# A change to a kernel

A Trainium2 kernel in raw Bass. Each change is traced through the code before it is run; then its result is given, and at the end why.

## The inputs

From the reference program:

~~~python
D_MODEL = 1024
BATCH = 1
SEQ = 256
DEPTH = 1
N_META = 16
RET_HEADS = 8
RET_QK_DIM = 128
RET_V_DIM = 128
RET_CHUNK = 128
ROPE_BASE = 10000.0
LRU_WIDTH = D_MODEL
LRU_BLOCKS = 4
LRU_BLOCK = LRU_WIDTH // LRU_BLOCKS
CONV_WIDTH = 4
LRU_C = 8.0
FFN_HIDDEN = ((8 * D_MODEL // 3 + 255) // 256) * 256
RET_QK = RET_HEADS * RET_QK_DIM
RET_V = RET_HEADS * RET_V_DIM
IN_COLS = 2 * RET_QK + 2 * RET_V + 2 * LRU_WIDTH + 2 * D_MODEL
NORM_EPS = 1e-6
CHUNK = 64
D_MIX = D_MODEL
D_MLSTM = D_MIX // 2
N_MLSTM_HEADS = 4
DH_MLSTM = D_MLSTM // N_MLSTM_HEADS
CONV_W = 4
D_GMLP = D_MIX - D_MLSTM
N_GMLP_GROUPS = 8
DG_GMLP = D_GMLP // N_GMLP_GROUPS
GMLP_BLOCK = 128
D_IN = 4 * D_MLSTM + 2 * N_MLSTM_HEADS + 2 * D_GMLP
N_EXPERT_GROUPS = 4
EXPERTS_PER_GROUP = 8
N_EXPERTS = N_EXPERT_GROUPS * EXPERTS_PER_GROUP
TOP_K = 2
D_FF_EXPERT = 512
MOE_BLOCK = 128
EPS = 1e-6
_drawn_inputs = setup_inputs
def setup_inputs(seed=0):
    out = dict(first_inputs(seed))
    for name, value in second_inputs(seed + 1).items():
        if name != "x":
            out[name + "_2"] = value
    return out
def setup_inputs(seed=0):
    import zlib
    import numpy as np
    out = dict(_drawn_inputs(seed))
    spreads = {}
    factors = {'lru_ba': 64.0,
     'lru_bx': 44.841,
     'b_igate_2': 64.0,
     'g_mlstm_out_2': 12.014,
     'g_gmlp_v_2': 49.28,
     'b_spatial_2': 64.0,
     'g_gmlp_out_2': 11.611,
     'b_router_group_2': 48.812,
     'b_router_expert_2': 24.703,
     'final_g_2': 8.382,
     'ffn_norm_w': 2.741,
     'norm2_g_2': 7.123}
    for name, (base, spread) in spreads.items():
        noise = np.random.default_rng([zlib.crc32(name.encode()), seed]).standard_normal(out[name].shape)
        drawn = base * np.exp(spread * noise) if base else spread * noise
        out[name] = __import__('jax').numpy.asarray(drawn.astype(out[name].dtype))
    for name, factor in factors.items():
        out[name] = (out[name] * factor).astype(out[name].dtype)
    return out
~~~

## The kernel

This version passes the check below. Parts that the changes do not touch are left out, as marked.

~~~python
from contextlib import ExitStack
import numpy as np
import concourse.bass as bass
from concourse import mybir
F32 = mybir.dt.float32
F32R = mybir.dt.float32r
ALU = mybir.AluOpType
ACT = mybir.ActivationFunctionType
AX = mybir.AxisListType
P = 128
D = 1024
KT = D // P
T = 256
NM = 16
TT = T + NM
# ... lines 16 to 24 left out
PAIRS = (20, 16)
RSZ = 2200
# ... lines 27 to 33 stand in the diff
    ang = (np.arange(TT, dtype=f)[:, None] * inv[None, :]).astype(f)
    cos, sin = np.cos(ang).astype(f), np.sin(ang).astype(f)
    cs = np.concatenate([cos, sin], axis=1)
# ... lines 37 to 69 left out
        self.sem, self.n = sem, 0
# ... lines 71 to 73 left out
SPAN = [(0, NM), (NM, P), (NM + P, P)]
NW = 3
N_YN, N_CH, N_FLAG, N_POS = 11, 34, 41, 53
PROJ = [("lru0", (0, 1, 2), (0, 1, 2), "DAD"), ("lru1", (0, 1, 2), (3, 4, 5), "DAD"),
# ... lines 78 to 98 left out
NAMES = [p[0] for p in PROJ]
# ... lines 100 to 118 left out
def build(nc, io, out):
    with ExitStack() as ctx:
        def sb(name, shape, dt=F32):
            return ctx.enter_context(nc.sbuf_tensor(name, shape, dt))
        def sem(name):
            return ctx.enter_context(nc.semaphore(name))
        ring = sb("ring", [P, NS, 4096])
        R = sb("R", [P, NREG, RSZ])
# ... lines 127 to 129 left out
        par = sb("par", [P, 160])
# ... lines 131 to 133 left out
        wr = sb("wr", [P, KT, 36])
        rb = sb("rb", [P, 36])
        bif = sb("bif", [4, 2])
        sml = R[:, 5, 2048:2176]
        c40 = sb("c40", [1, 40])
        psum = [ctx.enter_context(nc.psum_tensor(f"pb{i}", [P, 512], F32)) for i in range(8)]
# ... lines 140 to 147 left out
        wh8, wl8 = sb("wh8", [P, KT, 8], F32R), sb("wl8", [P, KT, 8], F32R)
# ... lines 149 to 157 left out
        X = reg(0, 2048, 2)
        prow = [R[:, 9, 0:128], R[:, 9, 128:256]]
        w_lru = R[:, 6:8, :].rearrange("p a b -> p (a b)")[:, 0:4096].rearrange("p (a g k n) -> p a g k n", a=2, g=4, k=2)
        XS = reg(2, 2048, 2)
# ... lines 162 to 165 left out
        vm = st[0:NM, 2:4, :].rearrange("p a b -> p (a b)")
# ... lines 167 to 176 left out
        gv, fg, fnw = R[:, 8, 896:1408], R[:, 9, 0:1024], R[:, 3, 0:1024]
        wsp = R[:, 1, 1024:2048].rearrange("p (g s) -> p g s", g=8)
        sq = reg(1)[:, 1024:2048].rearrange("p (a b) -> p a b", a=2)
        QK, qkT, cqT = reg(3, 2048, 2), R[:, 4, 0:8 * 259].rearrange("p (a b) -> p a b", a=8), reg(5, 2048, 8)
        VE = R[:, 6, 0:2 * 4 * 132].rearrange("p (t h d) -> p t h d", t=2, h=4)
        SO, UG = reg(7, 1024, 2), R[:, 7, 1024:2048].rearrange("p (a b) -> p a b", a=2)
        VG = reg(1, 1024, 2)
# ... lines 184 to 189 left out
        xT = ext[:, 12288:14336].rearrange("p (k t) -> p k t", k=8)
# ... lines 191 to 195 left out
        def gates2(i):
            return tmpb[:, i - 1, :]
        def prods(i):
            return st[:, i - 1, :]
        col, cuts = {}, []
        for page, names in enumerate((ROWS1, ROWS2)):
            at = 0
            for name, n in names:
                col[name] = page * P + at
                cuts.append((name, page, at, n))
                at += n
        assert [c for c in cuts if c[1] == 0][-1][2] + cuts[len(ROWS1) - 1][3] == P
# ... lines 208 to 215 stand in the diff
        s_ring = [sem(f"d_ring{i}") for i in range(NS + 4)]
        s_part, s_parT, s_lpad, s_spl, s_spa_ = (sem(n) for n in ("par_turned", "par_columns", "lru_pad", "splus", "splus_act"))
        s_sq, s_nv, s_np, s_xs, s_nt, s_nh, s_nl = (sem(n) for n in (
            "squares", "mean", "rstd", "x_scaled", "x_turned", "x_hi", "x_lo"))
        s_hi, s_lo, s_mm = sem("w_hi"), sem("w_lo"), sem("w_products")
        s_ea, s_ev = sem("out_by_act"), sem("out_by_dve")
# ... lines 222 to 224 left out
        s_hs, s_hd, s_ho, s_hc = (sem(n) for n in ("head_scores", "head_decayed", "head_out", "head_copied"))
        s_zt, s_zm, s_zh, s_zl = (sem(n) for n in ("z_turned", "z_product", "z_hi", "z_lo"))
        s_on, s_op, s_og = sem("o_mean"), sem("o_rstd"), sem("o_gated")
        s_gt, s_gh, s_gl = sem("go_turned"), sem("go_hi"), sem("go_lo")
# ... lines 229 to 234 stand in the diff
        s_wt, s_ws = sem("ws_turned"), sem("ws_masked")
        s_ms, s_md, s_me, s_mo, s_my = (sem(n) for n in ("m_scores", "m_weights", "m_exp", "m_out", "m_scaled"))
        s_vs, s_vn, s_vp, s_sp, s_gy = (sem(n) for n in ("vg_squares", "vg_dve", "vg_rstd", "spatial", "gated"))
        s_y, s_yp, s_yt, s_yh, s_yl = (sem(n) for n in ("y_dve", "y_rstd", "y_turned", "y_hi", "y_lo"))
# ... lines 239 to 249 left out
        for i, (_, _, kn, _, n) in enumerate(chunks):
# ... lines 251 to 256 left out
        USED, ACC, OUT = [], {}, {}
        n_mm, n_out, EA, EV = 0, {"A": 0, "D": 0}, [], []
        for p, (name, tiles, banks, by) in enumerate(PROJ):
# ... lines 260 to 274 left out
        def pieces_of(name):
            return PIECES[NAMES.index(name)]
# ... lines 277 to 306 left out
        def cut_view(t, c):
            _, _, kn, n = pieces[c]
            return t[:, c % NW, 0:kn * n].rearrange("p (k n) -> p k n", k=kn)
# ... lines 310 to 363 left out
        def gpsimd(e):
            def power(v, m=P):
                k = v.shape[-1]
                return e.tensor_tensor(v, v, desc[0:m, 37:37 + k], ALU.pow)
# ... lines 368 to 376 left out
            for dst, src in (
# ... lines 378 to 383 left out
                    (bif[:, 0:1], io["b_igate_2"].rearrange("a h -> h a")),
                    (bif[:, 1:2], io["b_fgate_2"].rearrange("a h -> h a"))):
                e.dma_start(dst, src).then_inc(s_c, 16)
            e.wait_ge(s_gm, 16)
# ... lines 388 to 396 stand in the diff
                             (fnw, io["final_norm_w"].rearrange("(a n) -> a n", a=1).partition_broadcast(P)[:, 0, :]),
                             (fg, io["final_g_2"].rearrange("(a n) -> a n", a=1).partition_broadcast(P)[:, 0, :])):
                e.dma_start(dst, src).then_inc(s_c2, 16)
            e.wait_ge(s_f1, 3)
# ... lines 401 to 406 left out
            power(gss).then_inc(s_yp, 1)
            e.wait_ge(s_y, 9)
            power(yss).then_inc(s_yp, 1)
# ... lines 410 to 418 stand in the diff
                    power(sml[:, 110 + i:111 + i]).then_inc(s_lp, 1)
# ... lines 420 to 425 left out
        def tensor(e):
            def turn(o, i, n):
                return e.transpose(o, i, ident[0:n, 0:n])
            def triple(o, x, kk, a, b, h, l, start, stop):
                e.matmul(o, x[0][:, kk, a:b], l, start=start, stop=False)
                e.matmul(o, x[1][:, kk, a:b], h, start=False, stop=False)
                return e.matmul(o, x[0][:, kk, a:b], h, start=False, stop=stop)
            def banks_free(p):
                if EA[p - 2] and p > 1:
                    e.wait_ge(s_ea, EA[p - 2])
                if EV[p - 2] and p > 1:
                    e.wait_ge(s_ev, EV[p - 2])
            def piece(name, c, x, whole):
                p = NAMES.index(name)
                _, tiles, banks, _ = PROJ[p]
                _, k0, kn, n = pieces[c]
                first, last = c == PIECES[p][0], c == PIECES[p][-1]
                h, l = cut_view(wh, c), cut_view(wl, c)
                e.wait_ge(s_lo, c + 1)
                for i, b in zip(tiles, banks):
                    a, m = SPAN[i]
                    a -= 0 if whole else NM
                    for k in range(kn):
                        t = triple(psum[b][0:m, 0:n], x, k0 + k, a, a + m, h[:, k, :], l[:, k, :], first and k == 0,
                                   last and k == kn - 1)
                    if last or i == tiles[-1]:
                        t.then_inc(s_mm, 1)
            def all_pieces(name, x, whole):
# ... lines 454 to 464 stand in the diff
                        at += m
                    t.then_inc(s_nt, 1)
            def turn4(b, src, j0):
                for j in (j0, j0 + 1):
                    for i in range(2):
                        t = turn(psum[b][:, (j - j0) * 256 + i * P:(j - j0) * 256 + (i + 1) * P],
                                 src[:, i, j * P:(j + 1) * P], P)
                return t
            e.wait_ge(s_x, 64)
            e.wait_ge(s_par, 16 * len(cuts))
# ... lines 475 to 481 stand in the diff
                for i in range(3):
                    e.wait_ge(*OUT[f"lru{c}", i])
                for k in range(4 * c, 4 * c + 4):
                    if k >= 2:
                        e.wait_ge(s_lruT, k - 1)
                    at = 0
                    for i in range(3):
                        m = SPAN[i][1]
                        src = (linm if i == 0 else lin[:, i - 1, :])[:, k * P:(k + 1) * P]
# ... lines 491 to 664 left out
            for q, c in enumerate(pieces_of("wo0")):
                piece("wo0", c, UA, False)
                if q == 0:
# ... lines 668 to 676 stand in the diff
                    e.wait_ge(*OUT[f"up{j}", i])
                    for k in range(nk):
                        t = turn(psum[1 + i][:, k * P:(k + 1) * P], prods(i)[:, k * P:(k + 1) * P], P)
                    t.then_inc(s_ft, 1)
            for j in range(7):
                if j < 6:
                    banks_free(NAMES.index(f"g{j}"))
# ... lines 684 to 721 stand in the diff
                for i in (1, 2):
                    e.wait_ge(*OUT[name, i])
# ... lines 724 to 780 left out
            def y_turn(half):
# ... lines 782 to 784 left out
                else:
                    e.wait_ge(s_y, N_YN)
                    e.wait_ge(s_yl, 2)
                for g in range(2):
# ... lines 789 to 800 stand in the diff
                    ws_turn(1)
                if q == 3:
# ... lines 803 to 809 stand in the diff
                    spatial(0)
# ... lines 811 to 817 stand in the diff
                else:
                    m_values(3)
                    y_turn(1)
# ... lines 821 to 839 stand in the diff
            e.wait_ge(s_c3, 32)
# ... lines 841 to 845 left out
            def experts(NQ):
                SEL, SWT, XG, YP, SW, HP, HT = expert_tiles()
# ... lines 848 to 906 left out
                def down(p, more):
                    e.wait_ge(s_ht, p + 1)
                    for n in range(2):
                        m = 6 * p + 4 + n
                        w = chunk_view(m)
                        e.wait_ge(*chunk_here(m))
                        if n:
                            g = p // 4 + 1
                            if more:
                                e.wait_ge(s_xgd, 4 * g + p % 4 + 1)
                            elif p:
                                e.wait_ge(s_ypd, p)
                        for k in range(4):
                            for j in range(2):
                                t = e.matmul(psum[3 - n][64 * j:64 * j + 64, :], HT[:, p % 2, k, 64 * j:64 * j + 64],
# ... lines 922 to 927 stand in the diff
                    if p:
# ... lines 929 to 956 left out
        def expert_tiles():
            SEL = R[:, 3, 0:2048].rearrange("p (z i n) -> p z i n", z=2, i=2)
# ... lines 959 to 965 left out
        def scalar(e):
            Copy = ACT.Copy
            def total(src, dst, m=P, w=D):
                return e.activation(square[0:m, 0:w], src, ACT.Square, accum_out=dst)
            state = [0]
            def hi():
                c = state[0]
                if c == len(pieces):
                    return
                state[0] += 1
                i, k, kn, n = pieces[c]
                if c == PIECES[i][0]:
                    e.wait_ge(*ring_turn(i))
                if c >= NW:
                    e.wait_ge(s_mm, USED[c - NW])
                e.activation(cut_view(wh, c), ring_view(i)[:, k:k + kn, :], Copy).then_inc(s_hi, 1)
# ... lines 982 to 991 stand in the diff
                e.dma_start(prow[page][at:at + n, :], par_rows(name)).then_inc(s_par, 16)
            e.wait_ge(s_x, 64)
            for i in range(3):
                m = SPAN[i][1]
                if i:
# ... lines 997 to 1003 stand in the diff
            e.activation(tmp8, tmp8, ACT.Ln).then_inc(s_spa_, 1)
# ... lines 1005 to 1021 left out
            def rot_copy(n):
                m, i = (NM, 0) if n in (6, 9) else (P, (1, 2, 1, 2, 1, 2, 0, 1, 2, 0)[n])
                c = (0, 0, 1, 1, 0, 0, 0, 1, 1, 1)[n]
                dst, a0 = (qT, SPAN[i][0] - NM) if n < 4 else (kT, SPAN[i][0])
# ... lines 1026 to 1030 left out
            def head_out(h):
# ... lines 1032 to 1035 left out
                for i in range(2):
                    if h:
                        e.wait_ge(s_hc, 3 * h)
                    e.activation(st[:, i, 256:384], psum[b][:, i * P:(i + 1) * P], ACT.Square,
# ... lines 1040 to 1050 stand in the diff
                hi()
            lin_out(0)
# ... lines 1053 to 1167 left out
            for q in range(4):
                hi()
                if q == 0:
                    for g in range(2, 4):
# ... lines 1172 to 1187 stand in the diff
                if j < 6:
                    for q, _ in enumerate(pieces_of(f"g{j}")):
# ... lines 1190 to 1200 stand in the diff
                    for _ in pieces_of(f"dn{j - 1}"):
                        hi()
# ... lines 1203 to 1228 stand in the diff
            e.wait_ge(s_rd, 2)
            e.activation(rows(2), rows(2), ACT.Exp, scale=-1.0).then_inc(s_ra, 1)
# ... lines 1231 to 1233 left out
            hi()
# ... lines 1235 to 1244 stand in the diff
            for i in range(2):
                e.wait_ge(*OUT["vg", i + 1])
                e.wait_ge(*((s_vs, 1) if i else (s_f1a, 4)))
# ... lines 1248 to 1254 left out
            hi()
# ... lines 1256 to 1262 stand in the diff
            hi()
            def y_hi(g, j0, b):
# ... lines 1265 to 1275 stand in the diff
                    y_hi(2, 0, 6)
# ... lines 1277 to 1287 stand in the diff
            e.wait_ge(s_rt_d, 29)
            e.activation(c1[:, 14:16], c1[:, 14:16], ACT.Exp).then_inc(s_rt_a, 1)
            def experts(NQ):
                SEL, SWT, XG, YP, SW, HP, HT = expert_tiles()
# ... lines 1292 to 1340 left out
        def vector(e):
            mult, add, sub = ALU.mult, ALU.add, ALU.subtract
            state = [0]
            def lo():
                c = state[0]
                if c == len(pieces):
                    return
                state[0] += 1
                i, k, kn, n = pieces[c]
                e.wait_ge(s_hi, c + 1)
                e.tensor_tensor(cut_view(wl, c), ring_view(i)[:, k:k + kn, :], cut_view(wh, c), sub).then_inc(s_lo, 1)
            def two(g, dst, src, b, sem_in, sem_out):
                e.wait_ge(sem_in, g + 1)
# ... lines 1354 to 1377 stand in the diff
            e.wait_ge(s_spa_, 1)
# ... lines 1379 to 1613 left out
            for q in range(4):
                lo()
                if q == 0:
                    for g in range(2, 4):
                        two(g, al[:, 2 * g:2 * g + 2, 0:T], ah[:, 2 * g:2 * g + 2, 0:T], (2, 5, 6, 7)[g], s_mh, s_ml)
# ... lines 1619 to 1634 stand in the diff
                if j < 6:
                    for q, _ in enumerate(pieces_of(f"g{j}")):
# ... lines 1637 to 1645 stand in the diff
                    for _ in pieces_of(f"up{j}"):
                        lo()
                    for i in (1, 2):
                        e.wait_ge(s_mm, ACC[f"up{j}", i])
# ... lines 1650 to 1688 stand in the diff
                e.wait_ge(s_qc, k // 2 + 1)
# ... lines 1690 to 1815 left out
            def y_lo(g, j0, b):
# ... lines 1817 to 1823 stand in the diff
            y_lo(1, 6, 5)
            e.wait_ge(*OUT["so", 2])
# ... lines 1826 to 1836 left out
            residual("o20", 0)
# ... lines 1838 to 1845 stand in the diff
            def step(op):
                op.then_inc(s_rt_d, route.up())
                e.wait_ge(s_rt_d, route.n)
            def both(c):
                return c1[:, c:c + 2]
            def wide(c, n):
# ... lines 1852 to 1859 stand in the diff
            d32 = desc[:, 0:32].rearrange("p (a n) -> p a n", a=1).broadcast_to([P, 2, 32])
            step(e.tensor_reduce(both(0), Lg, AX.X, ALU.max))
            step(e.tensor_tensor(G, Lg, wide(0, 4), sub))
# ... lines 1863 to 1925 left out
            def experts(NQ):
                SEL, SWT, XG, YP, SW, HP, HT = expert_tiles()
# ... lines 1928 to 1952 left out
                    e.tensor_scalar(XG[g % 2][:, k, :], psum[b][:, :], pc("norm2_g_2", k), None, mult).then_inc(s_xgd, 1)
# ... lines 1954 to 2026 left out
def kernel(**inputs):
# ... lines 2028 to 2030 left out
    arrays, io = {}, {}
# ... lines 2032 to 2035 left out
    for key, a in arrays.items():
        io[key[3:]] = nc.dram_tensor(key, a.shape, mybir.dt.from_np(a.dtype), kind="ExternalInput").ap()
# ... lines 2038 to 2041 left out
~~~

## The check

Each version is built for the chip and then run in the instruction-level simulator with its race detector on. The run must end, and the outputs must be finite and agree with the reference within bounds. A version can fail by a data race, a semaphore race, a deadlock, NaN or inf, wrong values, a read of memory that it has not written, or a refusal by the build. The simulator fills memory that was never written with NaN and refuses most reads of bytes that still belong to an earlier tile.

## Change 1, to the kernel above

~~~diff
--- before.py
+++ after.py
@@ -27,7 +27,7 @@
 NREG = 10
 ROWS1 = [("mix_norm_w", 8), ("conv_w", 32), ("conv_b", 8), ("lru_ba", 8), ("lru_bx", 8), ("lru_lambda", 8),
          ("ffn_norm_w", 8), ("norm1_g_2", 8), ("conv_qk_2", 32), ("norm2_g_2", 8)]
-ROWS2 = [("b_spatial_2", 8), ("g_mlstm_out_2", 4), ("g_gmlp_out_2", 4)]
+ROWS2 = [("b_spatial_2", 8), ("g_mlstm_out_2", 4), ("g_gmlp_out_2", 4), ("final_norm_w", 8)]
 def tables():
     f = np.float32
     inv = (f(10000.0) ** (-np.arange(0, 128, 2, dtype=f) / f(128))).astype(f)
@@ -208,8 +208,10 @@
         n_page2 = at
         def pc(name, i=0):
             return par[:, col[name] + i:col[name] + i + 1]
+        col["both_norms"] = P + n_page2
         def par_rows(name):
-            src = io[name].rearrange("a b -> (a b)") if len(io[name].shape) == 2 else io[name].rearrange("a b c -> (a b c)")
+            axes = ("a", "a b", "a b c")[len(io[name].shape) - 1]
+            src = io[name].rearrange(f"{axes} -> ({axes})")
             return src.rearrange("(r p) -> r p", p=P)
         s_desc, s_x, s_par, s_lru, s_c, s_dec = (sem(n) for n in ("d_desc", "d_x", "d_par", "d_lru", "d_c", "d_dec"))
         s_spa, s_c2, s_c3, s_out = (sem(n) for n in ("d_spa", "d_c2", "d_c3", "d_out"))
@@ -229,6 +231,7 @@
         s_m, s_mt, s_mh, s_ml = sem("mixed"), sem("mixed_turned"), sem("mixed_hi"), sem("mixed_lo")
         s_ft, s_fh, s_fl, s_h2 = (sem(n) for n in ("hidden_turned", "hidden_hi", "hidden_lo", "residual"))
         s_f1, s_f1a, s_f1p = sem("final_dve"), sem("final_squares"), sem("final_rstd")
+        s_dn, s_xn = sem("down_half"), sem("x_normed")
         s_w8h, s_w8l, s_gif, s_gia = sem("if_hi"), sem("if_lo"), sem("if_products"), sem("if_copied")
         s_qt, s_qc, s_cq, s_cs = sem("qk_turned"), sem("qk_copied"), sem("qk_conv"), sem("qk_silu")
         s_ra, s_rd, s_rc, s_rr = sem("rows_act"), sem("rows_dve"), sem("rows_turned"), sem("rows_columns")
@@ -388,9 +391,8 @@
             e.dma_start(reg(7)[:, 0:H1 * TT], io["dec"]).then_inc(s_dec, 16)
             e.wait_ge(s_on, 1)
             power(sml[:, 48:64]).then_inc(s_op, 1)
-            for i in (1, 2):
-                e.wait_ge(s_nv, 3 + i)
-                power(sml[:, i:i + 1]).then_inc(s_np, 1)
+            e.wait_ge(s_nv, 4)
+            power(sml[:, 1:3]).then_inc(s_np, 1)
             e.dma_start(wsp, io["w_spatial_2"][0].rearrange("g t s -> t g s")).then_inc(s_spa, 16)
             for dst, src in ((neg, io["neg"]), (tri, io["tri"]), (R[0:4, 8, 384:896], io["sel"][0:4, :]),
                              (gv, io["g_gmlp_v_2"].partition_broadcast(P)[:, 0, :]),
@@ -410,9 +412,8 @@
             e.wait_ge(s_y, N_YN)
             e.dma_start(tab, io["place"]).then_inc(s_c3, 16)
             e.dma_start(c40[:, :], io["blocks"]).then_inc(s_c3, 16)
-            for i in (1, 2):
-                e.wait_ge(s_nv, 5 + i)
-                power(sml[:, i:i + 1]).then_inc(s_np, 1)
+            e.wait_ge(s_nv, 5)
+            power(sml[:, 1:3]).then_inc(s_np, 1)
             def experts():
                 for i in range(2):
                     e.wait_ge(s_ln, 3 + 4 * i)
@@ -454,11 +455,11 @@
                 banks_free(NAMES.index(name))
                 for c in pieces_of(name):
                     piece(name, c, x, whole)
-            def norm_turn(r, tiles, scaled):
-                e.wait_ge(s_xs, scaled)
+            def norm_turn():
+                e.wait_ge(s_xs, 3)
                 for k in range(KT):
                     at = 0
-                    for i in tiles:
+                    for i in range(3):
                         m = SPAN[i][1]
                         src = (xsm if i == 0 else XS[:, i - 1, :])[:, k * P:(k + 1) * P]
                         t = turn(psum[k][:, at:at + m], src, m)
@@ -475,7 +476,7 @@
             turn(psum[6][:, 0:128], prow[0][0:P, :], P)
             turn(psum[6][:, 128:128 + n_page2], prow[1][0:n_page2, :], n_page2).then_inc(s_part, 1)
             e.wait_ge(s_parT, 1)
-            norm_turn(0, (0, 1, 2), 3)
+            norm_turn()
             e.wait_ge(s_nl, 8)
             UA, UB = (ah, al), (bh, bl)
             def lin_turn(c):
@@ -668,9 +669,16 @@
                     m_turn(1)
                 if q == 1:
                     e.wait_ge(s_ml, 4)
-            all_pieces("wo1", UA, False)
-            norm_turn(1, (1, 2), 5)
-            e.wait_ge(s_nl, 16)
+            def x_turn(name, j0, banks):
+                for i in (1, 2):
+                    e.wait_ge(*OUT[name, i])
+                turn4(banks[0], X, j0).then_inc(s_nt, 2)
+                turn4(banks[1], X, j0 + 2).then_inc(s_nt, 2)
+            banks_free(NAMES.index("wo1"))
+            for q, c in enumerate(pieces_of("wo1")):
+                piece("wo1", c, UA, False)
+                if q == 2:
+                    x_turn("wo0", 0, (2, 5))
             def hidden_turn(j):
                 nk = (512 if j < 5 else 256) // P
                 for i in (1, 2):
@@ -684,38 +692,60 @@
                     if j:
                         e.wait_ge(*OUT[f"g{j - 1}", 2])
                     for q, c in enumerate(pieces_of(f"g{j}")):
-                        piece(f"g{j}", c, UA, False)
+                        if j == 0:
+                            e.wait_ge(s_nl, (12, 12, 14, 16)[q])
+                        piece(f"g{j}", c, UB, False)
+                        if j == 0 and q == 0:
+                            x_turn("wo1", 4, (6, 7))
                         if j and q == 1:
                             hidden_turn(j - 1)
                 else:
                     hidden_turn(5)
+                def down(q, c, i, n, start, stop):
+                    h, l = cut_view(wh, c), cut_view(wl, c)
+                    return triple(psum[4 + 2 * i + n][:, :], UA, 4 * ((j - 1) % 2) + q, i * P, (i + 1) * P,
+                                  h[:, 0, n * 512:(n + 1) * 512], l[:, 0, n * 512:(n + 1) * 512], start, stop)
                 if j:
                     e.wait_ge(s_fl, 2 * j)
                     cs = pieces_of(f"dn{j - 1}")
+                if 0 < j < 6:
                     for q, c in enumerate(cs):
                         e.wait_ge(s_lo, c + 1)
-                        h, l = cut_view(wh, c), cut_view(wl, c)
                         for i in range(2):
                             for n in range(2):
-                                t = triple(psum[4 + 2 * i + n][:, :], UB, 4 * ((j - 1) % 2) + q, i * P, (i + 1) * P,
-                                           h[:, 0, n * 512:(n + 1) * 512], l[:, 0, n * 512:(n + 1) * 512],
-                                           j == 1 and q == 0, j == 6 and c == cs[-1])
+                                t = down(q, c, i, n, j == 1 and q == 0, False)
                         t.then_inc(s_mm, 1)
+                if j == 6:
+                    e.wait_ge(s_lo, cs[-1] + 1)
+                    for n in range(2):
+                        for q, c in enumerate(cs):
+                            for i in range(2):
+                                t = down(q, c, i, n, False, c == cs[-1])
+                            if n:
+                                t.then_inc(s_mm, 1)
+                        if n == 0:
+                            t.then_inc(s_dn, 1)
                 if j < 6:
                     if j:
                         e.wait_ge(s_fl, 2 * j)
                         e.wait_ge(*OUT[f"up{j - 1}", 2])
                     for c in pieces_of(f"up{j}"):
-                        piece(f"up{j}", c, UA, False)
+                        piece(f"up{j}", c, UB, False)
+            e.wait_ge(s_h2, 2)
+            turn4(2, X, 0).then_inc(s_nt, 2)
+            turn4(6, X, 2).then_inc(s_nt, 2)
             e.wait_ge(s_h2, 4)
-            norm_turn(2, (1, 2), 7)
-            e.wait_ge(s_nl, 24)
-            all_pieces("qk0", UA, False)
-            all_pieces("qk1", UA, False)
+            turn4(5, X, 4).then_inc(s_nt, 2)
+            turn4(7, X, 6).then_inc(s_nt, 2)
+            banks_free(NAMES.index("qk0"))
+            for q, c in enumerate(pieces_of("qk0")):
+                e.wait_ge(s_nl, 18 + 2 * q)
+                piece("qk0", c, UB, False)
+            all_pieces("qk1", UB, False)
             e.wait_ge(s_w8l, 1)
             for i in range(2):
                 for k in range(KT):
-                    t = triple(psum[2][:, 8 * i:8 * i + 8], UA, k, i * P, (i + 1) * P, wh8[:, k, :], wl8[:, k, :], k == 0,
+                    t = triple(psum[2][:, 8 * i:8 * i + 8], UB, k, i * P, (i + 1) * P, wh8[:, k, :], wl8[:, k, :], k == 0,
                                k == KT - 1)
             t.then_inc(s_gif, 1)
             for name in ("qk0", "qk1"):
@@ -789,12 +819,12 @@
                     turn4((2, 5)[g] if half else (6, 7)[g], Y, 4 * half + 2 * g).then_inc(s_yt, 1)
             banks_free(NAMES.index("ug"))
             for q, c in enumerate(pieces_of("ug")):
-                piece("ug", c, UA, False)
+                piece("ug", c, UB, False)
                 if q == 0:
                     gate_rows()
             banks_free(NAMES.index("vg"))
             for q, c in enumerate(pieces_of("vg")):
-                piece("vg", c, UA, False)
+                piece("vg", c, UB, False)
                 if q == 1:
                     ws_turn(0)
                 if q == 2:
@@ -803,7 +833,7 @@
                     rows_turned()
             banks_free(NAMES.index("vm"))
             for q, c in enumerate(pieces_of("vm")):
-                piece("vm", c, UA, False)
+                piece("vm", c, UB, False)
                 if q == 2:
                     m_scores(0)
                 if q == 3:
@@ -811,7 +841,7 @@
                     spatial(1)
             banks_free(NAMES.index("so"))
             for q, c in enumerate(pieces_of("so")):
-                piece("so", c, UA, False)
+                piece("so", c, UB, False)
                 if q < 3:
                     m_values(q)
                     m_scores(q + 1)
@@ -821,19 +851,24 @@
             e.wait_ge(s_yl, 2)
             banks_free(NAMES.index("o20"))
             for q, c in enumerate(pieces_of("o20")):
-                piece("o20", c, UB, False)
+                piece("o20", c, UA, False)
                 if q == 1:
                     y_turn(0)
                     e.wait_ge(s_yl, 4)
-            all_pieces("o21", UB, False)
-            e.wait_ge(s_yl, 4)
-            norm_turn(3, (1, 2), 9)
-            e.wait_ge(s_nh, 32)
+            banks_free(NAMES.index("o21"))
+            for q, c in enumerate(pieces_of("o21")):
+                piece("o21", c, UA, False)
+                if q == 2:
+                    e.wait_ge(s_yl, 4)
+                    x_turn("o20", 0, (2, 5))
+            x_turn("o21", 4, (6, 7))
+            e.wait_ge(s_nh, 28)
             e.wait_ge(s_c, 128)
-            for i in range(2):
-                for k in range(KT):
-                    t = e.matmul(psum[0][:, 64 * i:64 * i + 36], xT[:, k, i * P:(i + 1) * P], wr[:, k, :], start=k == 0,
-                                 stop=k == KT - 1)
+            for k in range(KT):
+                if k >= 4:
+                    e.wait_ge(s_nl, 21 + k)
+                for i in range(2):
+                    t = e.matmul(psum[i][:, 0:36], xT[:, k, i * P:(i + 1) * P], wr[:, k, :], start=k == 0, stop=k == KT - 1)
             t.then_inc(s_lg, 1)
             CH = st[:, 0, :].rearrange("p (a i n) -> p a i n", a=8, i=2)[:, 6]
             e.wait_ge(s_rt_d, N_CH)
@@ -922,6 +957,7 @@
                                              w[:, j, k, :], start=k == 0, stop=k == 3)
                         t.then_inc(s_ch, 1)
                 e.wait_ge(s_rt_d, N_POS)
+                e.wait_ge(s_xn, 2)
                 for p in range(NQ):
                     g = p // 4 + 1
                     more = g < NQ // 4
@@ -982,10 +1018,14 @@
             def two(g, dst, b, sem_in, sem_out):
                 e.wait_ge(sem_in, g % 4 + 1)
                 e.activation(dst, psum[b][:, :].rearrange("p (a b) -> p a b", a=2), Copy).then_inc(sem_out, 1)
-            def norm_hi(r, w, n, scale):
+            def norm_hi():
                 for k in range(KT):
-                    e.wait_ge(s_nt, 8 * r + k + 1)
-                    e.activation(ah[:, k, 0:n] if w is None else w[:, k, :], psum[k][:, 0:n], Copy,
+                    e.wait_ge(s_nt, k + 1)
+                    e.activation(ah[:, k, :], psum[k][:, 0:TT], Copy, scale=pc("mix_norm_w", k)).then_inc(s_nh, 1)
+            def x_hi(r, j0, b, dst, scale):
+                e.wait_ge(s_nt, 8 * r + j0 + 2)
+                for k in (j0, j0 + 1):
+                    e.activation(dst[:, k, :], psum[b][:, (k - j0) * T:(k - j0 + 1) * T], Copy,
                                  scale=pc(scale, k)).then_inc(s_nh, 1)
             e.dma_start(desc, io["desc"]).then_inc(s_desc, 16)
             for name, page, at, n in cuts[0::2]:
@@ -997,7 +1037,7 @@
                     e.wait_ge(s_sq, i)
                 total(xm if i == 0 else X[:, i - 1, :], sml[0:m, i:i + 1], m).then_inc(s_sq, 1)
             e.wait_ge(s_parT, 1)
-            norm_hi(0, None, TT, "mix_norm_w")
+            norm_hi()
             e.wait_ge(s_spl, 1)
             e.activation(tmp8, tmp8, ACT.Exp, scale=-1.0).then_inc(s_spa_, 1)
             e.wait_ge(s_spl, 3)
@@ -1040,11 +1080,12 @@
                                  accum_out=ssq[:, i, h:h + 1]).then_inc(s_hc, 1)
                 e.activation(O[:, :, h * P:(h + 1) * P], psum[b][:, 0:2 * P].rearrange("p (a b) -> p a b", a=2),
                              Copy).then_inc(s_hc, 1)
-            def gate_out(name, dst, c, func):
+            def gate_out(name, dst, c, func, scaled=False):
                 b = PROJ[NAMES.index(name)][2]
                 for i in (1, 2):
                     e.wait_ge(s_mm, ACC[name, i])
-                    e.activation(dst[:, i - 1, c * 512:(c + 1) * 512], psum[b[i - 1]][:, :], func).then_inc(s_ea, 1)
+                    e.activation(dst[:, i - 1, c * 512:(c + 1) * 512], psum[b[i - 1]][:, :], func,
+                                 scale=sml[:, i:i + 1] if scaled else 1.0).then_inc(s_ea, 1)
             for _ in range(NW):
                 hi()
             for q in range(4):
@@ -1172,16 +1213,18 @@
                         two(g, ah[:, 2 * g:2 * g + 2, 0:T], (2, 5, 6, 7)[g], s_mt, s_mh)
             for q in range(4):
                 hi()
+                if q == 2:
+                    x_hi(1, 0, 2, bh, "ffn_norm_w")
+                    x_hi(1, 2, 5, bh, "ffn_norm_w")
             for i in (1, 2):
                 e.wait_ge(*OUT["wo1", i])
                 e.wait_ge(s_sq, 2 + i)
                 total(X[:, i - 1, :], sml[:, i:i + 1]).then_inc(s_sq, 1)
-            norm_hi(1, None, T, "ffn_norm_w")
             def hidden_hi(j):
                 nk = (512 if j < 5 else 256) // P
                 for i in (1, 2):
                     e.wait_ge(s_ft, 2 * j + i)
-                    e.activation(bh[:, 4 * (j % 2):4 * (j % 2) + nk, (i - 1) * P:i * P],
+                    e.activation(ah[:, 4 * (j % 2):4 * (j % 2) + nk, (i - 1) * P:i * P],
                                  psum[1 + i][:, 0:nk * P].rearrange("p (a c) -> p a c", a=nk), Copy).then_inc(s_fh, 1)
             for j in range(7):
                 n = 512 if j < 5 else 256
@@ -1190,11 +1233,16 @@
                         if j and q == 1:
                             hidden_hi(j - 1)
                         hi()
+                        if j == 0 and q == 0:
+                            x_hi(1, 4, 6, bh, "ffn_norm_w")
+                            x_hi(1, 6, 7, bh, "ffn_norm_w")
+                    if j == 0:
+                        e.wait_ge(s_np, 4)
                     for i in (1, 2):
                         e.wait_ge(s_mm, ACC[f"g{j}", i])
                         if j:
                             e.wait_ge(*OUT[f"up{j - 1}", i])
-                        e.activation(gates2(i)[:, 0:n], psum[i - 1][:, 0:n], ACT.Silu).then_inc(s_ea, 1)
+                        e.activation(gates2(i)[:, 0:n], psum[i - 1][:, 0:n], ACT.Silu, scale=sml[:, i:i + 1]).then_inc(s_ea, 1)
                 else:
                     hidden_hi(5)
                 if j:
@@ -1203,26 +1251,33 @@
                 if j < 6:
                     for _ in pieces_of(f"up{j}"):
                         hi()
+            e.wait_ge(s_parT, 2)
+            for j0, b in ((0, 2), (2, 6), (4, 5), (6, 7)):
+                x_hi(2, j0, b, bh, "both_norms")
             for i in range(2):
-                e.wait_ge(s_h2, 2 * i + 2)
+                e.wait_ge(s_h2, 3 + i)
                 e.wait_ge(s_sq, 5)
                 if i:
                     e.wait_ge(s_f1a, 1)
                 total(X[:, i, :], sml[:, 108 + i:109 + i]).then_inc(s_f1a, 1)
-            for i in range(2):
-                e.wait_ge(s_f1, i + 1)
-                e.wait_ge(s_f1a, 2 + i)
-                total(XS[:, i, :], sml[:, 1 + i:2 + i]).then_inc(s_f1a, 1)
-            norm_hi(2, None, T, "norm1_g_2")
             e.wait_ge(s_c, 128)
             e.activation(wh8[:, :, :], wif, Copy).then_inc(s_w8h, 1)
             for c in range(2):
-                for _ in range(4):
+                for q in range(4):
                     hi()
+                    if c == 0 and q == 1:
+                        for i in range(2):
+                            e.wait_ge(s_f1, i + 1)
+                            e.wait_ge(s_f1a, 2 + i)
+                            total(XS[:, i, :], sml[:, 1 + i:2 + i]).then_inc(s_f1a, 1)
+                if c == 0:
+                    e.wait_ge(s_f1, 9)
                 e.wait_ge(s_mm, ACC[f"qk{c}", 1])
-                e.activation(QK[:, 0, c * 512:(c + 1) * 512], psum[3 * c][:, :], Copy).then_inc(s_ea, 1)
+                e.activation(QK[:, 0, c * 512:(c + 1) * 512], psum[3 * c][:, :], Copy, scale=sml[:, 1:2]).then_inc(s_ea, 1)
             e.wait_ge(s_gif, 1)
-            e.activation(sml[:, 112:128], psum[2][:, 0:16], Copy).then_inc(s_gia, 1)
+            for i in range(2):
+                t = e.activation(sml[:, 112 + 8 * i:120 + 8 * i], psum[2][:, 8 * i:8 * i + 8], Copy, scale=sml[:, 1 + i:2 + i])
+            t.then_inc(s_gia, 1)
             for g in range(4):
                 two(g, qkT[:, 2 * g:2 * g + 2, 3:259], (5, 6, 7, 5)[g], s_qt, s_qc)
             hi()
@@ -1235,10 +1290,10 @@
             hi()
             e.wait_ge(s_rd, 9)
             e.activation(rows(0), rows(0), ACT.Exp, scale=-1.0).then_inc(s_ra, 1)
-            gate_out("ug", UG, 0, ACT.Gelu_apprx_tanh)
-            for q in range(4):
-                hi()
-            gate_out("vg", VG, 0, ACT.Gelu_apprx_tanh)
+            gate_out("ug", UG, 0, ACT.Gelu_apprx_tanh, True)
+            for q in range(4):
+                hi()
+            gate_out("vg", VG, 0, ACT.Gelu_apprx_tanh, True)
             hi()
             e.wait_ge(s_cq, 32)
             e.activation(flat(cqT), flat(cqT), ACT.Silu).then_inc(s_cs, 1)
@@ -1256,7 +1311,7 @@
             for i in (1, 2):
                 e.wait_ge(s_mm, ACC["vm", i])
                 e.activation(VE[:, i - 1, :, 0:128], psum[i - 1][:, :].rearrange("p (h d) -> p h d", h=4),
-                             Copy).then_inc(s_ea, 1)
+                             Copy, scale=sml[:, i:i + 1]).then_inc(s_ea, 1)
             for q in range(3):
                 hi()
                 m_exp(q + 1)
@@ -1265,11 +1320,11 @@
                 e.wait_ge(s_yt, g + 1)
                 for j in (j0, j0 + 1):
                     s_ = pc("g_mlstm_out_2", j) if j < 4 else pc("g_gmlp_out_2", j - 4)
-                    t = e.activation(bh[:, j, :], psum[b][:, (j - j0) * 256:(j - j0 + 1) * 256], Copy, scale=s_)
+                    t = e.activation(ah[:, j, 0:T], psum[b][:, (j - j0) * 256:(j - j0 + 1) * 256], Copy, scale=s_)
                 t.then_inc(s_yh, 1)
             y_hi(0, 4, 2)
             y_hi(1, 6, 5)
-            gate_out("so", SO, 0, ACT.Sigmoid)
+            gate_out("so", SO, 0, ACT.Sigmoid, True)
             for q in range(4):
                 hi()
                 if q == 1:
@@ -1277,11 +1332,15 @@
                     y_hi(3, 2, 7)
             for q in range(4):
                 hi()
+            x_hi(3, 0, 2, xT, "norm2_g_2")
+            x_hi(3, 2, 5, xT, "norm2_g_2")
             for i in (1, 2):
                 e.wait_ge(*OUT["o21", i])
                 e.wait_ge(*((s_sq, 6) if i == 2 else (s_vs, 2)))
                 total(X[:, i - 1, :], sml[:, i:i + 1]).then_inc(s_sq, 1)
-            norm_hi(3, xT, T, "norm2_g_2")
+            e.wait_ge(s_np, 5)
+            for i in range(2):
+                e.activation(XS[:, i, :], X[:, i, :], Copy, scale=sml[:, 1 + i:2 + i]).then_inc(s_xn, 1)
             M = st[:, 0, :].rearrange("p (a i n) -> p a i n", a=8, i=2)
             e.wait_ge(s_rt_d, 3)
             e.activation(M[:, 1, :, 0:4], M[:, 0, :, 0:4], ACT.Exp).then_inc(s_rt_a, 1)
@@ -1354,24 +1413,32 @@
                 e.tensor_tensor(dst, psum[b][:, :].rearrange("p (a b) -> p a b", a=2), src, sub).then_inc(sem_out, 1)
             def mean(v, n):
                 return e.tensor_scalar(v, v, 1.0 / n, EPS, mult, add)
-            def norm_lo(r, n, scale):
+            def norm_lo():
                 for k in range(KT):
+                    e.wait_ge(s_nh, k + 1)
+                    e.scalar_tensor_tensor(al[:, k, :], psum[k][:, 0:TT], pc("mix_norm_w", k), ah[:, k, :], mult,
+                                           sub).then_inc(s_nl, 1)
+            def x_lo(r, j0, b, scale):
+                for k in (j0, j0 + 1):
                     e.wait_ge(s_nh, 8 * r + k + 1)
-                    e.scalar_tensor_tensor(al[:, k, 0:n], psum[k][:, 0:n], pc(scale, k), ah[:, k, 0:n], mult,
-                                           sub).then_inc(s_nl, 1)
-            def norm_scale(n, i):
+                    e.scalar_tensor_tensor(bl[:, k, :], psum[b][:, (k - j0) * T:(k - j0 + 1) * T], pc(scale, k), bh[:, k, :],
+                                           mult, sub).then_inc(s_nl, 1)
+            def norm_scale(i):
                 m = SPAN[i][1]
                 v = sml[0:m, i:i + 1]
-                e.wait_ge(s_sq, n)
+                e.wait_ge(s_sq, i + 1)
                 mean(v, D).then_inc(s_nv, 1)
-                e.wait_ge(s_np, n)
+                e.wait_ge(s_np, i + 1)
                 return e.tensor_scalar(xsm if i == 0 else XS[:, i - 1, :], xm if i == 0 else X[:, i - 1, :], v, None, mult)
             e.wait_ge(s_part, 1)
             e.tensor_copy(par[:, 0:128 + n_page2], psum[6][:, 0:128 + n_page2]).then_inc(s_parT, 1)
+            e.wait_ge(s_parT, 1)
+            e.tensor_tensor(par[:, P + n_page2:P + n_page2 + 8], par[:, col["final_norm_w"]:col["final_norm_w"] + 8],
+                            par[:, col["norm1_g_2"]:col["norm1_g_2"] + 8], mult).then_inc(s_parT, 1)
             for i in range(3):
-                norm_scale(i + 1, i).then_inc(s_xs, 1)
+                norm_scale(i).then_inc(s_xs, 1)
             e.wait_ge(s_parT, 1)
-            norm_lo(0, TT, "mix_norm_w")
+            norm_lo()
             e.memset(lruT[:, :, 0:3], 0.0).then_inc(s_lpad, 1)
             lam = par[:, col["lru_lambda"]:col["lru_lambda"] + 8]
             e.scalar_tensor_tensor(tmp8, lam, -1.0, lam, mult, ALU.max).then_inc(s_spl, 1)
@@ -1619,16 +1686,16 @@
             residual("wo0", 0)
             for q in range(4):
                 lo()
+                if q == 2:
+                    x_lo(1, 0, 2, "ffn_norm_w")
+                    x_lo(1, 2, 5, "ffn_norm_w")
             residual("wo1", 1)
-            for i in (1, 2):
-                norm_scale(3 + i, i).then_inc(s_xs, 1)
-            norm_lo(1, T, "ffn_norm_w")
             def hidden_lo(j):
                 nk = (512 if j < 5 else 256) // P
                 for i in (1, 2):
                     at = (slice(None), slice(4 * (j % 2), 4 * (j % 2) + nk), slice((i - 1) * P, i * P))
                     e.wait_ge(s_fh, 2 * j + i)
-                    e.tensor_tensor(bl[at], psum[1 + i][:, 0:nk * P].rearrange("p (a c) -> p a c", a=nk), bh[at],
+                    e.tensor_tensor(al[at], psum[1 + i][:, 0:nk * P].rearrange("p (a c) -> p a c", a=nk), ah[at],
                                     sub).then_inc(s_fl, 1)
             for j in range(7):
                 n = 512 if j < 5 else 256
@@ -1637,9 +1704,14 @@
                         if j and q == 1:
                             hidden_lo(j - 1)
                         lo()
+                        if j == 0 and q == 0:
+                            x_lo(1, 4, 6, "ffn_norm_w")
+                            x_lo(1, 6, 7, "ffn_norm_w")
+                            e.wait_ge(s_sq, 5)
+                            mean(sml[:, 1:3], D).then_inc(s_nv, 1)
                 else:
                     hidden_lo(5)
-                if j:
+                if 0 < j < 6:
                     for _ in pieces_of(f"dn{j - 1}"):
                         lo()
                 if j < 6:
@@ -1650,39 +1722,52 @@
                         e.wait_ge(*OUT[f"g{j}", i])
                         if j:
                             e.wait_ge(s_ft, 2 * (j - 1) + i)
-                        e.tensor_tensor(prods(i)[:, 0:n], gates2(i)[:, 0:n], psum[1 + i][:, 0:n], mult).then_inc(s_ev, 1)
-            e.wait_ge(s_mm, ACC["dn5"])
-            for i in range(2):
-                for c in range(2):
+                        e.scalar_tensor_tensor(prods(i)[:, 0:n], psum[1 + i][:, 0:n], sml[:, i:i + 1], gates2(i)[:, 0:n], mult,
+                                               mult).then_inc(s_ev, 1)
+            for c in range(2):
+                e.wait_ge(*((s_mm, ACC["dn5"]) if c else (s_dn, 1)))
+                for i in range(2):
                     v = X[:, i, c * 512:(c + 1) * 512]
                     e.tensor_tensor(v, v, psum[4 + 2 * i + c][:, :], add).then_inc(s_h2, 1)
-            s1, ss = sml[:, 108:110], sml[:, 1:3]
-            e.wait_ge(s_c2, 96)
-            for i in range(2):
-                e.wait_ge(s_h2, 2 * i + 2)
-                e.tensor_tensor(XS[:, i, :], X[:, i, :], fnw, mult).then_inc(s_f1, 1)
-            e.wait_ge(s_f1a, 2)
-            mean(s1, D).then_inc(s_f1, 1)
-            e.wait_ge(s_f1p, 1)
-            e.wait_ge(s_f1a, 4)
-            e.tensor_tensor(ss, ss, s1, mult).then_inc(s_f1, 1)
-            e.wait_ge(s_f1, 4)
-            e.tensor_tensor(ss, ss, s1, mult).then_inc(s_f1, 1)
-            e.wait_ge(s_f1, 5)
-            mean(ss, D).then_inc(s_f1, 1)
-            for i in range(2):
-                e.tensor_scalar(X[:, i, :], XS[:, i, :], s1[:, i:i + 1], None, mult).then_inc(s_f1, 1)
-            e.wait_ge(s_f1p, 2)
-            for i in range(2):
-                e.tensor_scalar(XS[:, i, :], XS[:, i, :], s1[:, i:i + 1], ss[:, i:i + 1], mult, mult).then_inc(s_xs, 1)
-            norm_lo(2, T, "norm1_g_2")
+            x_lo(2, 0, 2, "both_norms")
+            x_lo(2, 2, 6, "both_norms")
+            lo()
+            x_lo(2, 4, 5, "both_norms")
+            lo()
+            x_lo(2, 6, 7, "both_norms")
             e.wait_ge(s_w8h, 1)
             e.tensor_tensor(wl8[:, :, :], wif, wh8[:, :, :], sub).then_inc(s_w8l, 1)
+            s1, ss = sml[:, 108:110], sml[:, 1:3]
+            def scales(q):
+                if q == 0:
+                    e.wait_ge(s_c2, 96)
+                    for i in range(2):
+                        e.wait_ge(s_h2, 3 + i)
+                        e.tensor_tensor(XS[:, i, :], X[:, i, :], fnw, mult).then_inc(s_f1, 1)
+                    e.wait_ge(s_f1a, 2)
+                    mean(s1, D).then_inc(s_f1, 1)
+                if q == 2:
+                    e.wait_ge(s_f1p, 1)
+                    e.wait_ge(s_f1a, 4)
+                    e.tensor_tensor(ss, ss, s1, mult).then_inc(s_f1, 1)
+                    e.wait_ge(s_f1, 4)
+                    e.tensor_tensor(ss, ss, s1, mult).then_inc(s_f1, 1)
+                    e.wait_ge(s_f1, 5)
+                    mean(ss, D).then_inc(s_f1, 1)
+                    for i in range(2):
+                        e.tensor_scalar(X[:, i, :], XS[:, i, :], s1[:, i:i + 1], None, mult).then_inc(s_f1, 1)
+                if q == 3:
+                    e.wait_ge(s_f1p, 2)
+                    e.tensor_tensor(ss, ss, s1, mult).then_inc(s_f1, 1)
             for c in range(2):
-                for _ in range(4):
+                for q in range(4):
                     lo()
+                    if c == 0:
+                        scales(q)
+                if c == 0:
+                    e.wait_ge(s_f1, 9)
                 e.wait_ge(s_mm, ACC[f"qk{c}", 2])
-                e.tensor_copy(QK[:, 1, c * 512:(c + 1) * 512], psum[1 + 3 * c][:, :]).then_inc(s_ev, 1)
+                e.tensor_scalar(QK[:, 1, c * 512:(c + 1) * 512], psum[1 + 3 * c][:, :], ss[:, 1:2], None, mult).then_inc(s_ev, 1)
             e.memset(qkT[:, :, 0:3], 0.0).then_inc(s_one, 1)
             e.memset(VE[:, :, :, 128:129], 1.0).then_inc(s_one, 1)
             def conv_qk(k):
@@ -1817,7 +1902,7 @@
                 e.wait_ge(s_yh, g + 1)
                 for j in (j0, j0 + 1):
                     s_ = pc("g_mlstm_out_2", j) if j < 4 else pc("g_gmlp_out_2", j - 4)
-                    t = e.scalar_tensor_tensor(bl[:, j, :], psum[b][:, (j - j0) * 256:(j - j0 + 1) * 256], s_, bh[:, j, :],
+                    t = e.scalar_tensor_tensor(al[:, j, 0:T], psum[b][:, (j - j0) * 256:(j - j0 + 1) * 256], s_, ah[:, j, 0:T],
                                                mult, sub)
                 t.then_inc(s_yl, 1)
             y_lo(0, 4, 2)
@@ -1838,8 +1923,13 @@
             for q in range(4):
                 lo()
             residual("o21", 1)
-            for i in (1, 2):
-                norm_scale(5 + i, i).then_inc(s_xs, 1)
+            for j0, b in ((4, 6), (6, 7)):
+                e.wait_ge(s_nt, 24 + j0 + 2)
+                for k in (j0, j0 + 1):
+                    e.tensor_scalar(xT[:, k, :], psum[b][:, (k - j0) * T:(k - j0 + 1) * T], pc("norm2_g_2", k), None,
+                                    mult).then_inc(s_nl, 1)
+            e.wait_ge(s_sq, 7)
+            mean(sml[:, 1:3], D).then_inc(s_nv, 1)
             L = st[:, 1, 0:72].rearrange("p (i n) -> p i n", i=2)
             M = st[:, 0, :].rearrange("p (a i n) -> p a i n", a=8, i=2)
             route = Tally(s_rt_d)
@@ -1852,8 +1942,9 @@
                 return c1[:, c:c + 2].unsqueeze(2).broadcast_to([P, 2, n])
             e.wait_ge(s_c, 128)
             e.wait_ge(s_lg, 1)
-            step(e.tensor_tensor(L[:, :, :], psum[0][:, 0:128].rearrange("p (i n) -> p i n", i=2)[:, :, 0:36],
-                                 rb[:, :].rearrange("p (a n) -> p a n", a=1).broadcast_to([P, 2, 36]), add))
+            e.wait_ge(s_np, 5)
+            e.scalar_tensor_tensor(L[:, 0, :], psum[0][:, 0:36], sml[:, 1:2], rb[:, :], mult, add)
+            step(e.scalar_tensor_tensor(L[:, 1, :], psum[1][:, 0:36], sml[:, 2:3], rb[:, :], mult, add))
             Lg, Le = L[:, :, 0:4], L[:, :, 4:36]
             G, E4 = M[:, 0, :, 0:4], M[:, 1, :, 0:4]
             dg4 = desc[:, 32:36].rearrange("p (a n) -> p a n", a=1).broadcast_to([P, 2, 4])
~~~

### Trace

1. Hunks in order.
- ROWS2 gains `final_norm_w` (8); `both_norms` column; `par_rows` for 1-D.
- New semaphores `s_dn`, `s_xn`.
- gpsimd: one `power(sml[:, 1:3])` per norm, at `s_nv` 4 and 5.
- Tensor: `norm_turn` only for the first norm; `x_turn`/`turn4` turn raw `X` into banks 2,5,6,7, `s_nt` by 2. FFN and second-block projections read UB, hidden and y read UA. `down` for j=6 is split by n.
- Router logits: banks 0 and 1. Experts wait `s_xn`.
- Scalar: `x_hi`, output scales from `sml`, moved totals, `XS` written here.
- Vector: `x_lo`, `both_norms`, two moved `lo()` calls, `scales`, logits scaled.

2. Par page. Page 2 holds 8+4+4+8 = 24 rows. `both_norms` is column 152, so the product writes 152:160, exactly the end of `par` [P, 160]. The PSUM copy covers 128+24 columns, the transpose width. `s_par` is counted by `len(cuts)`. The product waits `s_parT` 1 and raises it to 2; scalar waits 2 before `x_hi(2, ...)`, and vector's use follows `s_nh`. Whether `tmp8` lies in `par` is in omitted lines.

3. `s_nt`, `s_nh`, `s_nl`. First norm: 8 each. Norm 1: `turn4` gives 10, 12, 14, 16; `x_hi` waits 8+j0+2 = 10, 12, 14, 16. Norm 2 gives 18 to 24. Norm 3 gives 26 to 32; scalar adds four to `s_nh` (28), vector adds four to `s_nl` (28) after waits 30 and 32. Tensor waits `s_nh` 28 and `s_nl` 21+k = 25..28. All counts meet.

4. Small counts. `s_nv` is 3, then 4, 5; `s_np` likewise. `s_sq` goes 3 to 5 after wo1, 7 after o21. `s_xs` stops at 3, and the printed later waits on it are gone. `s_f1`: 1, 2 for `XS`, 3 mean, 4 and 5 products, 6 mean, 7 and 8 for `X`, 9 for `ss*s1`; both engines wait 9 before scaling QK. gpsimd's visible wait of 3 still fits.

5. Does wo1 deadlock? With NW = 3 pieces prepared ahead, at q=2 scalar's `hi()` waits for wo1 piece 2, then `x_hi` waits for the turn behind it. Tensor's `x_turn("wo0", ...)` needs only the wo0 residual, already on vector's queue before this loop. Piece 3 was split at q=0. In g0, piece 0 needs `s_nl` 12, already raised by `x_lo(1,0)` and `x_lo(1,2)`; then the wo1 half is turned, and pieces 2 and 3 wait 14 and 16. Vector reaches that `x_lo` after `lo()` for g0 piece 3, which needs only piece 0 used. It advances.

6. Does the end of the FFN deadlock? Both dn5 pieces and qk0 piece 0 are split by the end of the up5 loop. Tensor issues n=0, raises `s_dn`, then the n=1 loop raises `s_mm` once per piece, so two increments as before. Scalar's two `hi()` need those. Vector adds bank 4 and 6, giving `s_h2` 2, then 5 and 7, giving 4. Tensor turns columns 0:512 after 2, the rest after 4. Vector's two omitted `lo()` calls reappear between the `x_lo` calls, so qk0 pieces 1 and 2 are split. Pieces wait 18, 20, 22, 24. No cycle.

7. Banks against writes. Norm 1: banks 2,5,6,7 held m turns, released by `s_ml` 4. Norm 2: bank 2 was last hidden, released by `s_fl` 12; bank 6 was read by `s_h2` 2; 5 and 7 by `s_h2` 4. QK outputs use 0,1,3,4. Norm 3: `s_yl` 4 is awaited before 2,5. Logits use banks 0 and 1 after `OUT["o20", i]`; k now runs outside i, and separate banks keep each `start` from clearing the other's bits. The bank tables for wo and o2 are omitted.

8. Operand buffers. `x_hi(1, ...)` writes bh only after a transpose behind all earlier UB matmuls; the Trainium skill's TensorE page says matmuls complete in program order. Norm 2 rewrites bh after up5. Hidden goes into ah after wo1, y into ah after dn5. bh is now live through `so`; its placement, and whether `xT` overlaps ah, al, wh or wl while o21's piece 3 still runs, are in omitted lines.

9. Same-bank reads. `x_hi` reads bank 2 twice, k=0 and k=1, with an increment after each. `x_lo` for k=0 waits `8 * r + k + 1`, so it may read bank 2 while scalar reads k=1 there. The Trainium skill's PSUM page counts two reads of one bank by ScalarE and VectorE as a collision on the chip. Is it a race here? Both are reads of disjoint or equal data, and neither writes, so no byte changes under either. The check's stated definition of a race includes a bank conflict, so whether read against read is reported remains open. The old norm had one k per bank and avoided this; `y_hi` increments after both.

10. Scales. Gate: scalar waits `s_np` 4, then Silu with `sml[:, i:i+1]`. Vector's up product waits the gate's `OUT`, so it sees the same value. `total(XS, ...)` overwrites `sml[:, 1:3]` after `s_f1`, behind vector's last up product. A per-row rstd commutes with a projection that acts on columns, and column gains are kept in `pc`. For the double norm, raw X times `final_norm_w * norm1_g_2`, scaled by s1 and the second rstd, equals the old value; `ss*s1` gives exactly that. ug, vg, vm, so, gates and both QK halves are scaled.

11. X and XS hazards. `X = XS*s1` comes after vector's `x_lo(2, 6, 7)`, so the raw turns are complete, and after `s_f1a` 4, so totals are complete. `fnw` shares region 3 with QK; QK writes wait `s_f1` 9, after fnw is read. Scalar writes the final `XS` after `s_np` 5 and raises `s_xn` to 2, which tensor awaits before the gather.

12. Logits. The first fused product has no increment; `step` waits the second's. The skill calls VectorE's queue strict FIFO, so the second's completion covers the first. One PSUM input each, fp32 scalars: legal.

13. Weighing. No counted wait falls short, and each visible rewrite of X, XS, bh, ah and the banks has an ordering. The riskiest new access is `x_lo` beside `x_hi` in one bank; `e.wait_ge(s_nh, 8 * r + k + 1)` orders the data but not the bank. If reads against reads are reported, that is the first failure, as a bank conflict. Omitted aliasing of `xT` is second. The forecast is a pass, with that reservation.

Verdict before the run: it passes the check (chance of passing: 66 in 100).

### Result

The version failed with a data race.

~~~text
PsumBankConflict: PSUM bank conflict (core 0): DVE READ(pb2) and the earlier Activation READ(pb2) both use PSUM bank 2, partitions 0-31, and nothing orders them: the earlier instruction is Activation instruction #225 and engine DVE is only synchronized with Activation instructions through #224.
Prior Instruction I-2679 : ACT Activation out=[dt.float32r@bh_set+256:[[2048, 128], [1, 256]]] in=[dt.float32@pb2_set+256:[[512, 128], [1, 256]], 0, dt.float32@par_set+73:[[160, 128], [1, 1]], 0] func=ActivationFunctionType.Copy  update:S[x_hi]++1
Current Instruction I-3999 : DVE TensorScalarPtr wait:S[x_hi]>=9 out=[dt.float32r@bl_set:[[2048, 128], [1, 256]]] in=[dt.float32@pb2_set:[[512, 128], [1, 256]], dt.float32@par_set+72:[[160, 128], [1, 1]], dt.float32r@bh_set:[[2048, 128], [1, 256]]] op0=AluOpType.mult reverse0=False op1=AluOpType.subtract reverse1=False apply_transpose=False is_tensor_scalar_addr=False is_scalar_tensor_tensor=True is_tensor_tensor_scan=False negate_second_output=False  update:S[x_lo]++1
~~~

## Trying a fix

Step 9 found this: DVE's wait `S[x_hi]>=9` is `8 * r + k + 1` at r=1, k=0, while Activation #225 reads pb2+256 for k=1. The wait must count both reads, 8r+j0+2, as `y_hi` does for its pair.

~~~diff
--- before.py
+++ after.py
@@ -1420,6 +1420,6 @@
                                            sub).then_inc(s_nl, 1)
             def x_lo(r, j0, b, scale):
+                e.wait_ge(s_nh, 8 * r + j0 + 2)
                 for k in (j0, j0 + 1):
-                    e.wait_ge(s_nh, 8 * r + k + 1)
                     e.scalar_tensor_tensor(bl[:, k, :], psum[b][:, (k - j0) * T:(k - j0 + 1) * T], pc(scale, k), bh[:, k, :],
                                            mult, sub).then_inc(s_nl, 1)
~~~

Every `x_lo` now starts after both `x_hi` reads of its bank, for banks 2, 5, 6 and 7 in both norms that use it. The scalar engine waits for nothing between the two reads, so the higher count adds no cycle. The third turn splits its banks between the engines and needs no mend. What remains is a fault hidden behind this one, likely in the left-out placement of `xT`, `tmp8` or `square`. Chance of passing: 79 in 100.

The patched version passed the check.

The pass confirms the cause: the patch cures the fault by holding DVE's first read until both Activation reads are done; nothing was run on a chip. It gives up only the overlap of the first `x_lo` operation with the second `x_hi` read of that bank, which was itself the conflict. The rest of the change stays. The forecast's guess about the left-out `xT`, `tmp8` and `square` did not show as a fault in the check.

## Why change 1 failed

The rule that decides is the message's own: reads of one bank and quadrant by two engines need an order. The Trainium skill's PSUM page agrees for a chip, where ScalarE and VectorE reads raise `PSUM_COLLISION` even at disjoint columns. A chip would be harmed whenever the reads overlap (not run). The old `norm_hi` kept one k per bank, `psum[k]`, so the per-k count covered that bank's single Activation read.

The trace in hindsight. Step 9 found the pair, then argued "neither writes, so no byte changes under either" and left open whether read against read is reported. The harm on a chip was answerable beforehand: the PSUM page says that colliding readers mostly get wrong data, so intact stored bytes protect nothing. The step also said that the check's stated definition of a race includes a bank conflict, but the printed check does not name one; the message is what shows that it is reported.

`y_hi`, which step 9 cited, increments once after both reads and showed the needed shape.

Step 13 listed the case as a reservation and still forecast a pass, although its own words were "orders the data but not the bank". Its sentence "No counted wait falls short" was false, since the wait in `x_lo` fell one increment short for the first k of each pair. Step 7 checked banks mainly for reuse by later writes and did not pair the two readers. The aliasing of `xT` that step 13 ranked second was not a found fault, and the patched version passed without touching it.

To carry over. When a change packs several slices that used one PSUM bank each into a shared bank, recount the waits so that every access by one engine is ordered against every access by another engine to the same bank and quadrant, reads included.
